# A change to a kernel

A Trainium2 kernel in raw Bass. Each change is traced through the code before it is run; then its result is given, and at the end why.

## The inputs

From the reference program:

~~~python
D_MODEL = 1024
BATCH = 1
SEQ = 256
DEPTH = 1
N_HEADS = 8
HEAD_DIM = 64
ATTN_WIDTH = N_HEADS * HEAD_DIM
ROPE_THETA = 10000.0
MOBA_BLOCK = 256
MOBA_TOPK = 3
Q_CHUNK = 64
SSM_GROUP_SIZE = 16
SSM_GROUPS = 32
SSM_WIDTH = SSM_GROUPS * SSM_GROUP_SIZE
SSM_STATE = 64
DT_MIN = 0.001
DT_MAX = 0.1
IN_WIDTH = SSM_WIDTH + 3 * ATTN_WIDTH + 2 * D_MODEL
N_EXPERTS = 32
TOP_K = 4
D_FF = D_MODEL
SWIGLU_ALPHA = 1.702
SWIGLU_LIMIT = 7.0
MOE_BLOCK = 128
NORM_EPS = 1e-6
NEG_INF = -1e30
DEPTH_2 = 2
NEG_INF_2 = -1e30
TINY = 1e-30
D_FF_2 = 2816
Q_BLOCK = 128
MLA_HEADS = 8
MLA_NOPE = 64
MLA_ROPE = 32
MLA_V = 64
MLA_Q_LORA = 256
MLA_KV_LORA = 128
GLA_HEADS = 4
GLA_DK = 64
GLA_DV = 128
GLA_GATE_RANK = 16
GLA_GATE_TAU = 16.0
GLA_CHUNK = 64
NSA_HEADS = 16
NSA_KV_GROUPS = 4
NSA_HEAD_DIM = 64
NSA_CMP_LEN = 32
NSA_CMP_STRIDE = 16
NSA_CMP_HIDDEN = 128
NSA_SEL_LEN = 64
NSA_TOP_N = 16
NSA_WINDOW = 512
NSA_Q_BLOCK = 64
NSA_FORCE_SCORE = 1e4
HY_IN = sum(HY_SPLITS)
def setup_inputs(seed=0):
    out = dict(first_inputs(seed))
    for name, value in second_inputs(seed + 1).items():
        if name != "x":
            out[name + "_2"] = value
    return out
def setup_inputs(seed=0):
    import zlib
    import numpy as np
    out = dict(_drawn_inputs(seed))
    spreads = {}
    factors = {'ffn_post_g': 3.179,
     'ssm_lam_re': 200.0,
     'b_gate': 8.0,
     'b_up': 8.0,
     'b_down': 8.0,
     'ffn_norm_2': 3.745,
     'mix_norm_2': 3.271,
     'mla_q_norm_2': 8.0,
     'mla_kv_norm_2': 8.0,
     'gla_b_a_2': 3.35,
     'gla_out_norm_2': 7.688,
     'nsa_pos_k_2': 21.42,
     'final_norm_2': 22.846,
     'nsa_pos_v_2': 23.142,
     'ssm_c_re': 4.657}
    for name, (base, spread) in spreads.items():
        noise = np.random.default_rng([zlib.crc32(name.encode()), seed]).standard_normal(out[name].shape)
        drawn = base * np.exp(spread * noise) if base else spread * noise
        out[name] = jnp.asarray(drawn.astype(out[name].dtype))
    for name, factor in factors.items():
        out[name] = (out[name] * factor).astype(out[name].dtype)
    return out
~~~

## The kernel

This version passes the check below. Parts that the changes do not touch are left out, as marked.

~~~python
from contextlib import ExitStack
import numpy as np
import concourse.bass as bass
from concourse import mybir
F32 = mybir.dt.float32
F32R = mybir.dt.float32r
BF16 = mybir.dt.bfloat16
I32 = mybir.dt.int32
ALU = mybir.AluOpType
ACT = mybir.ActivationFunctionType
AX_X = mybir.AxisListType.X
P = 128
S = 256
TT = S // P
D = 1024
# ... lines 16 to 19 left out
E = 32
# ... lines 21 to 28 left out
MOE_STEPS = 2
MOE_COLS = 512
MOE_PIECE = 4096
# ... lines 32 to 49 left out
HEADS, HD = 8, 64
MLA_H, MLA_NOPE, MLA_ROPE, MLA_V = 8, 64, 32, 64
MLA_QK = MLA_NOPE + MLA_ROPE
# ... lines 53 to 55 left out
NSA_H, NSA_G = 16, 4
CMP_LEN, CMP_STRIDE, CMP_HID = 32, 16, 128
N_CMP = (S - CMP_LEN) // CMP_STRIDE + 1
# ... lines 59 to 78 left out
    at, out = 0, {}
# ... lines 80 to 83 left out
PARAM_AT, PARAM_W = offsets(PARAMS)
CONST_AT, CONST_W = offsets(CONSTS)
ANGLE_AT, ANGLE_W = offsets([(n, w) for n, _, _, w in ANGLES])
# ... lines 87 to 109 left out
class Steps:
    def __init__(self, engine, sem):
        self.engine, self.sem, self.n = engine, sem, 0
    def mark(self, instruction):
        instruction.then_inc(self.sem, 1)
        self.n += 1
        return instruction
    def wait(self, at=None):
        self.engine.wait_ge(self.sem, self.n if at is None else at)
# ... lines 119 to 124 left out
        self.src, self.lo, self.width, self.slot, self.at, self.free, self.sem, self.landed = src, lo, width, slot, at, free, sem, landed
class Batch:
    def __init__(self, q, k, v, out, low=None, first=True, last=True, gate=None, cmp=None):
        self.q, self.k, self.v, self.out, self.low, self.first, self.last, self.gate, self.cmp = q, k, v, out, low, first, last, gate, cmp
# ... lines 129 to 181 left out
    before = list(order)
# ... lines 183 to 198 left out
    for at, j in enumerate(NSA_ORDER):
# ... lines 200 to 206 left out
def par(k, name, a=None, b=None):
    lo, hi = PARAM_AT[name]
    return k["params"][:, lo + (a or 0):(lo + b if b is not None else hi)]
def con(k, name, a=None, b=None):
    lo, hi = CONST_AT[name]
    return k["consts"][:, lo + (a or 0):(lo + b if b is not None else hi)]
def spread(ap, n):
    return ap.unsqueeze(1).to_broadcast([ap.shape[0], n, ap.shape[1]])
# ... lines 215 to 224 left out
    k["vs"].mark(dve.tensor_tensor(k["cond"][:, KT:2 * KT], k["cond"][:, 0:KT], k["cond"][:, 2 * KT:3 * KT], ALU.mult))
# ... lines 226 to 235 left out
    bank = k["ps"][(4, 0, 1)[g]]
# ... lines 237 to 246 left out
    bank = k["ps"][g]
    pe.wait_ge(it.sem, it.landed)
    for c in range(4):
        at = it.at + c * 512
        mm = pe.matmul(bank[32 * c:32 * c + 32, :], k["cond"][:, KT + kt:KT + kt + 1].to_broadcast([P, 32]), k["ring"][it.slot][:, at:at + 512], start=kt == 0, stop=kt == KT - 1)
    mm.then_inc(s["ada_ready"], 1)
def ada_vector(k, dve, g):
    s, vs = k["sig"], k["vs"]
    if g == 0:
        it, at = k["plan"]["ada2"], 2 * ADA_GROUP
    else:
        it = k["plan"][f"tail{g}"]
        at = it.at
        dve.wait_ge(it.sem, it.landed)
    r, bank = k["ada_r"][:, g, :], k["ps"][(4, 0, 1)[g]]
    bias, gain = (k["ring"][it.slot][:, at + i * 512:at + (i + 1) * 512] for i in range(2))
# ... lines 263 to 266 left out
    if plus:
        lo, hi = plus
        vs.mark(dve.scalar_tensor_tensor(out=r[lo:hi, :], in0=r[lo:hi, :], scalar=1.0, in1=gain[lo:hi, :], op0=ALU.add, op1=ALU.mult))
    if times:
        lo, hi = times
# ... lines 272 to 285 left out
    at = 4 * (kt % 4) + kt // 4
# ... lines 287 to 292 left out
    bank = wide_bank(g, c)
# ... lines 294 to 298 left out
def ada_wide_scalar(k, act, i):
    s = k["sig"]
    g, c = divmod(i, 4)
    bank = wide_bank(g, c)
    at = (2 + 2 * g) * D + c * 512
    act.wait_ge(s["wide_ready"], i + 1)
    act.activation(k["rows"][:, at:at + 512], k["ps"][bank][:, :], ACT.Copy).then_inc(s["wide_read"], 1)
def angles_vector(k, dve):
    s = k["sig"]
    vs = k["vs"]
# ... lines 309 to 311 left out
    for name, col, freq, w in ANGLES:
        lo, hi = ANGLE_AT[name]
# ... lines 314 to 324 left out
        vs.mark(dve.scalar_tensor_tensor(out=ang, in0=turns, scalar=-part, in1=ang, op0=ALU.mult, op1=ALU.add))
# ... lines 326 to 340 left out
def norm_stats_scalar(k, act, i):
    s = k["sig"]
    for t in range(TT):
        act.wait_ge(s["x_ready"], 2 * i + t + 1)
        act.activation(k["xn"][:, t, :], k["x"][:, t, :], ACT.Square, accum_out=k["ss"][:, t:t + 1]).then_inc(s["sumsq"], 1)
# ... lines 346 to 349 left out
def stream_squares_scalar(k, act, i):
    s = k["sig"]
    for t in range(TT):
        act.wait_ge(s["x_ready"], stream_at(i) + 3 + t)
        act.activation(k["xn"][:, t, :], k["x"][:, t, :], ACT.Square, accum_out=k["ss"][:, t:t + 1]).then_inc(s["sumsq"], 1)
# ... lines 355 to 357 left out
    s, vs = k["sig"], k["vs"]
# ... lines 359 to 417 left out
def norm_rows_vector(k, dve, i):
    s = k["sig"]
    vs = k["vs"]
# ... lines 421 to 425 left out
    for t in range(TT):
        dve.tensor_scalar(k["xn"][:, t, :], k["x"][:, t, :], k["ss"][:, 4 + t:5 + t], None, ALU.mult).then_inc(s["xn_ready"], 1)
# ... lines 428 to 454 left out
def project_tensor(k, pe, names, base, ncols, src, kts, start, part=None, banks=(0, 1, 2, 3), norm=None):
# ... lines 456 to 459 left out
    for at, m in enumerate(steps):
# ... lines 461 to 464 left out
        if kt == 0:
            pe.wait_ge(k["landed"][it.slot], it.landed)
            if u - len(banks) >= start:
                pe.wait_ge(s["proj_act"] if t == 0 else s["proj_dve"], (u - len(banks)) // 2 + 1)
# ... lines 469 to 477 left out
def project_read(k, eng, t, base, dsts, part=None, banks=(0, 1, 2, 3), norm=None):
    s = k["sig"]
    for j in part or range(len(dsts)):
        dst = dsts[j]
# ... lines 482 to 484 left out
        bank = k["ps"][banks[u % len(banks)]][:, 0:d.shape[1]]
        if norm is not None:
            eng.wait_ge(s["xn_ready"], 2 * norm + 2)
        scale = k["ss"][:, 4 + t:5 + t] if norm is not None else 1.0
        if t == 0:
            eng.activation(d, bank, ACT.Copy, scale=scale).then_inc(s["proj_act"], 1)
        elif norm is not None:
            eng.tensor_scalar(d, bank, scale, None, ALU.mult).then_inc(s["proj_dve"], 1)
# ... lines 493 to 501 left out
        self.names, self.ncols, self.base, self.norm, self.at, self.rooms, self.ready = names, ncols, base, norm, at, rooms, ready
# ... lines 503 to 514 left out
    for sem, at in e.ready(k, j, half):
# ... lines 516 to 564 left out
def rope_rotate(eng, steps, dst, src, nh, half, cos, sin, tmp):
# ... lines 566 to 568 left out
    lo, hi = src[:, :, 0:half], src[:, :, half:2 * half]
# ... lines 570 to 577 left out
def angle(k, table, name, p=P):
    lo, hi = ANGLE_AT[name]
    return table[0:p, lo:hi]
def ssm_prep_vector(k, dve):
    s, vs, w = k["sig"], k["vs"], k["ssm_small"]
# ... lines 583 to 603 left out
    s, vs, w = k["sig"], k["vs"], k["ssm_small"]
# ... lines 605 to 647 left out
def ssm_prep_scalar(k, act, part):
    s = k["sig"]
    n = SSM_TILES
    if part == 0:
        act.activation(k["ssm_small"][:, 0:n], par(k, "log_dt"), ACT.Exp).then_inc(s["ssm_prep_act"], 1)
        return
    act.wait_ge(s["ssm_prep_dve"], 1)
    act.activation(k["ssm_small"][:, 3 * n:4 * n], k["ssm_small"][:, n:2 * n], ACT.Exp).then_inc(s["ssm_prep_act"], 1)
# ... lines 656 to 658 left out
    s, vs, n = k["sig"], k["vs"], SSM_TILES
# ... lines 660 to 664 left out
        at = i * n + q * SSM_Q + jj
# ... lines 666 to 672 left out
        vs.mark(dve.scalar_tensor_tensor(out=a[:, jj, :], in0=time, scalar=state(6, jj), in1=b[:, jj, :], op0=ALU.mult, op1=ALU.subtract))
    vs.wait()
    for jj in range(SSM_Q):
        vs.mark(dve.scalar_tensor_tensor(out=a[:, jj, :], in0=time, scalar=state(7, jj), in1=a[:, jj, :], op0=ALU.mult, op1=ALU.add))
# ... lines 677 to 689 left out
def ssm_trig_scalar(k, act, q):
# ... lines 691 to 693 left out
    act.activation(k["table"][:, q, 1, :, :], a, ACT.Sin, scale=TURN).then_inc(s["trig_done"], 1)
    act.activation(k["table"][:, q, 0, :, :], b, ACT.Sin, scale=-TURN, bias=k["quarter"][:, 0:1]).then_inc(s["trig_done"], 1)
# ... lines 696 to 699 left out
    at = 4096 + 1024 * (i % 2)
# ... lines 701 to 704 left out
    s, vs = k["sig"], k["vs"]
# ... lines 706 to 715 left out
    s, vs = k["sig"], k["vs"]
# ... lines 717 to 726 left out
    s, vs = k["sig"], k["vs"]
# ... lines 728 to 757 left out
    lo = PARAM_AT["d_skip"][0]
# ... lines 759 to 788 left out
        j, at = divmod(m, 2 * KT)
# ... lines 790 to 796 left out
        lo = it.at + (kt % 4) * 512
# ... lines 798 to 844 left out
    k["vs"].mark(dve.tensor_tensor(y, y, k["ssm_sig"][:, b, :], ALU.mult))
# ... lines 846 to 857 left out
def turn_read(k, eng, jobs, base, parity):
    s = k["sig"]
    for j, (dst, n, cols, *gain) in enumerate(jobs):
# ... lines 861 to 865 left out
        if parity == 0:
            eng.activation(dst, src, ACT.Copy, scale=gain[0] if gain else 1.0).then_inc(s["heads_T_act"], 1)
        elif gain:
            eng.tensor_scalar(dst, src, gain[0], None, ALU.mult).then_inc(s["heads_T_dve"], 1)
        else:
            eng.tensor_copy(dst, src).then_inc(s["heads_T_dve"], 1)
# ... lines 872 to 876 left out
def turned_copy(k, eng, scalar, job, bank, ready):
# ... lines 878 to 881 left out
    if scalar:
        eng.activation(dst, src, ACT.Copy, scale=gain[0] if gain else 1.0).then_inc(s["heads_T_act"], 1)
    elif gain:
        eng.tensor_scalar(dst, src, gain[0], None, ALU.mult).then_inc(s["heads_T_dve"], 1)
    else:
        eng.tensor_copy(dst, src).then_inc(s["heads_T_dve"], 1)
# ... lines 888 to 901 left out
def attend_tensor(k, pe, batches, out_free=None, between=None, after=None, fill=None, single=False):
    s = k["sig"]
    fill = fill or {}
    mask, ident = k["mask_b"][:, 0, :], k["mask_b"][:, 1, :]
    def score(u):
        if u.n - u.first_n >= 3:
            pe.wait_ge(s["pT_copied"], u.n - 2)
        banks = [k["ps"][2 * (u.n % 3) + side] for side in range(2)]
        for lo, keys, t in ((0, P, 0), (P, S, 1)):
# ... lines 911 to 917 left out
        for side in range(2):
# ... lines 919 to 933 left out
        for side in range(2):
            pe.matmul(o[HD * side:HD * (side + 1), 0:S], u.v(side, 0), k["probT"][:, u.n % 2, side, 0:S], start=u.first, stop=False)
        for side in range(2):
# ... lines 937 to 941 left out
    score(batches[0])
    if between is not None:
        between()
    score(batches[1])
    for n, u in enumerate(batches):
        if n + 2 < len(batches):
            if ("score", n + 2) in fill:
                fill["score", n + 2]()
            score(batches[n + 2])
        if ("turn", n) in fill:
            fill["turn", n]()
        turn(u)
        if n >= 1:
            weigh(batches[n - 1])
        if after is not None and n in after:
            after[n]()
# ... lines 958 to 974 stand in the diff
        vs.mark(dve.tensor_scalar(st[:, 2, :, :], st[:, 2, :, :], TINY, None, ALU.max))
# ... lines 976 to 988 stand in the diff
        low_part(dve, u.low, k["ps"][6 + u.pair % 2][:, 0:S], u.out).then_inc(s["o_low"], 1)
    maxima(batches[0])
    maxima(batches[1])
    for n, u in enumerate(batches):
        normalise(u)
        if fill is not None and n in fill:
            fill[n]()
        if n + 2 < len(batches):
            maxima(batches[n + 2])
        if n >= 2 and batches[n - 2].last and u.low is not None:
            low(batches[n - 2])
    if batches[-1].low is not None:
        if ending is not None:
            ending()
# ... lines 1003 to 1018 stand in the diff
        act.wait_ge(s["pT_ready"], u.n + 1)
        b = 2 * (u.n % 3)
        act.activation(k["probT"][:, u.n % 2, :, :], k["banks"][:, b:b + 2, 0:3 * P], ACT.Copy).then_inc(s["pT_copied"], 1)
    def out(u):
        act.wait_ge(s["o_ready"], u.pair + 1)
        act.activation(u.out, out_bank(k, u, single)[:, 0:S], ACT.Copy).then_inc(s["o_copied"], 1)
    exps(batches[0])
    for n, u in enumerate(batches):
        if n + 1 < len(batches):
            exps(batches[n + 1])
        elif ending is not None:
            ending()
        turned_copy(u)
        if n >= 1 and batches[n - 1].last:
            out(batches[n - 1])
    out(batches[-1])
# ... lines 1035 to 1043 left out
def mla_batches(k):
    out = []
    for h in range(0, MLA_H, 2):
        out.append(Batch(
            q=lambda side, t, h=h: k["mqT"][0:MLA_QK, h + side, t * P:(t + 1) * P],
            k=lambda side, n, h=h: k["mkT"][0:MLA_QK, h + side, 0:n],
            v=lambda side, t, h=h: k["mkv"][:, t, (h + side) * P + MLA_NOPE:(h + side + 1) * P],
            out=k["cat_hi"][:, h // 2, :], low=k["cat_lo"][:, h // 2, :]))
    return attend_batches(out, 4, 4)
def nsa_batches(k):
    out = []
    for h in range(0, NSA_H, 2):
        g, at = h // (NSA_H // NSA_G), 3 * h
        for br, (kT, v) in enumerate(((k["ksT"], k["nkv"]), (k["kwT"], k["nwv"]))):
            quad = 32 * (h // 2 % 4)
            out.append(Batch(
                q=lambda side, t, h=h: k["nqT"][HD * side:HD * (side + 1), h // 2, t * P:(t + 1) * P],
# ... lines 1061 to 1067 stand in the diff
MERGE_AT = {name: i + 1 for i, name in enumerate(MERGE_SPLITS)}
def merge_item(p):
    return f"merge{p // 3}" if isinstance(p, int) else f"w_out{int(p[3:]) // 2}"
# ... lines 1071 to 1073 left out
    lo = merge_columns(p)
    return k["ring"][k["plan"][merge_item(p)].slot][:, lo:lo + 2048]
def merge_low(k, p):
    slot, lo = k["plan"][merge_item(p)].slot, merge_columns(p)
# ... lines 1078 to 1095 left out
def merge_split_low(k, dve, p):
    s = k["sig"]
    dve.wait_ge(s["in_w_hi"], MERGE_AT[p])
    low_part(dve, merge_low(k, p), merge_plain(k, p), merge_high(k, p)).then_inc(s["in_w_lo"], 1)
def rows_split_high(k, act, name, rows):
    act.activation(k[name + "_hi"][:, :, :], rows, ACT.Copy).then_inc(k["sig"]["in_w_hi"], 1)
def rows_split_low(k, dve, name, rows):
    s = k["sig"]
    dve.wait_ge(s["in_w_hi"], MERGE_AT[name])
    low_part(dve, k[name + "_lo"][:, :, :], rows, k[name + "_hi"][:, :, :]).then_inc(s["in_w_lo"], 1)
# ... lines 1106 to 1116 left out
def merge_part_tensor(k, pe, p):
    s = k["sig"]
    i, r = divmod(p, 3)
    rows = "m" if r < 2 else ("ys", "ya")[i % 2]
# ... lines 1121 to 1129 left out
    hi, lo = merge_high(k, p), merge_low(k, p)
# ... lines 1131 to 1194 left out
    s, vs = k["sig"], k["vs"]
# ... lines 1196 to 1207 left out
def mix_out_tensor(k, pe, half, t, c):
# ... lines 1209 to 1216 left out
    hi, lo = merge_high(k, f"out{2 * half + c}"), merge_low(k, f"out{2 * half + c}")
# ... lines 1218 to 1259 left out
def stream_split_low(k, dve):
    s = k["sig"]
    dve.wait_ge(s["in_w_hi"], MERGE_AT["hT"])
    low_part(dve, k["m_lo"][:, :, :], k["hT"][:, :, :], k["m_hi"][:, :, :]).then_inc(s["in_w_lo"], 1)
# ... lines 1264 to 1286 left out
        self.names, self.at, self.kts, self.base = names, at, kts, base
# ... lines 1288 to 1346 left out
def post_norm_scalar(k, act, sem, sem_at, src, done, base):
    s = k["sig"]
    for u in range(4):
        if sem is not None:
# ... lines 1351 to 1356 left out
def post_norm_vector(k, dve, src, done, base, row):
    s, vs = k["sig"], k["vs"]
# ... lines 1359 to 1362 left out
        vs.mark(dve.tensor_tensor(k["xn"][:, t, half * 512:(half + 1) * 512], src(half, t), g, ALU.mult))
# ... lines 1364 to 1373 left out
    for t in range(TT):
        dve.scalar_tensor_tensor(out=k["x"][:, t, :], in0=k["xn"][:, t, :], scalar=k["ss"][:, 4 + t:5 + t], in1=k["x"][:, t, :], op0=ALU.mult, op1=ALU.add).then_inc(s["x_ready"], 1)
# ... lines 1376 to 1384 left out
def moe_norm_vector(k, dve):
    s, vs = k["sig"], k["vs"]
# ... lines 1387 to 1390 left out
        vs.mark(dve.tensor_tensor(k["xn"][:, t, cols(half)], k["total"][:, t, cols(half)], k["rows"][:, 5 * D + half * 512:5 * D + (half + 1) * 512], ALU.mult))
    def added(t, half):
        dve.scalar_tensor_tensor(out=k["x"][:, t, cols(half)], in0=k["xn"][:, t, cols(half)], scalar=k["ss"][:, 4 + t:5 + t], in1=k["x"][:, t, cols(half)], op0=ALU.mult, op1=ALU.add).then_inc(s["x_ready"], 1)
# ... lines 1394 to 1411 left out
        self.n, self.p, self.at, self.width, self.light = n, p, at, width, width == 32
# ... lines 1413 to 1425 left out
        self.at = {e.v: e for e in events}
# ... lines 1427 to 1507 left out
    at = 16 + 4 * (kt % 4) + kt // 4
    return k["fcol"][:, at:at + 1]
def router_shift(k, kt):
    at = 2 + 4 * (kt % 4) + kt // 4
# ... lines 1512 to 1518 left out
    lo = PARAM_AT["router_w"][0]
    act.wait_ge(s["gcol_done"], 2)
    for kt in range(KT):
        ins = act.activation(k["wr"][:, kt * E:(kt + 1) * E], k["params"][:, lo + kt * E:lo + (kt + 1) * E], ACT.Copy, scale=router_gain(k, kt))
# ... lines 1523 to 1525 left out
    lo = PARAM_AT["router_w"][0]
# ... lines 1527 to 1529 left out
def router_stats_scalar(k, act):
    s = k["sig"]
    for t in range(TT):
        act.wait_ge(s["x_ready"], 2 + t + 1)
        act.activation(k["xn"][:, t, :], k["x"][:, t, :], ACT.Square, accum_out=k["ss"][:, t:t + 1]).then_inc(s["sumsq"], 1)
# ... lines 1535 to 1542 left out
    s, vs = k["sig"], k["vs"]
# ... lines 1544 to 1559 left out
def token_rows_vector(k, dve, t, part):
    s, vs = k["sig"], k["vs"]
    xn = k["xn"][:, t, :]
    if part == 0:
        vs.mark(dve.scalar_tensor_tensor(out=xn, in0=k["x"][:, t, :], scalar=k["ss"][:, 4 + t:5 + t], in1=k["rows"][:, 4 * D:5 * D], op0=ALU.mult, op1=ALU.mult))
    else:
        vs.wait()
        dve.tensor_tensor(xn, xn, k["rows"][:, 3 * D:4 * D], ALU.add).then_inc(s["xn_ready"], 1)
# ... lines 1568 to 1591 left out
    bank = k["ps"][6]
# ... lines 1593 to 1598 left out
    bank = k["ps"][5]
# ... lines 1600 to 1608 left out
    for kind, rows in enumerate((k["place"], k["wtok"])):
# ... lines 1610 to 1624 left out
def router_vector(k, dve):
    s, vs = k["sig"], k["vs"]
# ... lines 1627 to 1631 left out
        vs.mark(dve.scalar_tensor_tensor(out=lg[:, t, :], in0=k["ps"][6][:, t * E:(t + 1) * E], scalar=k["ss"][:, 4 + t:5 + t], in1=k["router_c"][:, :], op0=ALU.mult, op1=ALU.add))
    vs.wait()
    for t in range(TT):
        vs.mark(dve.max(out=k["top8"][:, t, :], in_=lg[:, t, :]))
# ... lines 1636 to 1646 left out
    vs.mark(dve.scalar_tensor_tensor(out=k["level"][:, :, :], in0=cum, scalar=TOP_K + 0.5, in1=k["level"][:, :, :], op0=ALU.is_lt, op1=ALU.mult))
# ... lines 1648 to 1653 left out
    vs.mark(dve.scalar_tensor_tensor(out=k["keys"][0:w, :], in0=k["ps"][6][0:w, 2 * E:3 * E], scalar=float(E), in1=con(k, "tie_row")[0:w, :], op0=ALU.mult, op1=ALU.add))
    vs.mark(dve.scalar_tensor_tensor(out=k["counts"][0:w, 1:2], in0=k["ps"][7][0:w, 0:1], scalar=float(E), in1=con(k, "tie_col")[0:w, :], op0=ALU.mult, op1=ALU.add))
# ... lines 1656 to 1665 left out
        vs.mark(dve.scalar_tensor_tensor(out=k["place"][:, t, :], in0=k["ps"][5][:, t * E:(t + 1) * E], scalar=1.0, in1=k["chosen"][:, t, :], op0=ALU.add, op1=ALU.mult))
# ... lines 1667 to 1679 left out
        ins = dve.tensor_scalar(k["wtok"][:, t, :], k["wtok"][:, t, :], k["stat"][:, 0, 6 + t:7 + t], None, ALU.mult)
# ... lines 1681 to 1683 left out
    dve.tensor_reduce(k["crowded"][0:1, :], k["most"][0:1, :], AX_X, ALU.max).then_inc(s["router_dve"], 1)
# ... lines 1685 to 1693 left out
def bias_split_vector(k, dve):
    s, vs = k["sig"], k["vs"]
    lo, hi = slice(E, 2 * E), slice(2 * E, 3 * E)
# ... lines 1697 to 1707 left out
    dve.tensor_copy(parts[hi, :], r[hi, :]).then_inc(s["moe_bias"], 1)
# ... lines 1709 to 1718 left out
def router_scalar(k, act):
    s = k["sig"]
    act.wait_ge(s["router_dve"], ROUTER_DVE["router_in"])
    for t in range(TT):
        act.activation(k["wexp"][:, t, :], k["logits"][:, t, :], ACT.Exp, bias=k["stat"][:, 0, 2 + t:3 + t]).then_inc(s["router_exp"], 1)
# ... lines 1724 to 1778 left out
def moe_tensor(k, pe, sweep, part="whole"):
# ... lines 1780 to 1789 left out
    def gate_up(e, between):
        v, u = e.v, e.unit
        q, n = u.n // 2, u.width
        bank = k["ps"][v % 2]
        at = u.n % 2 * MOE_SLOTS
        x = k["xeT"][:, q % 2, :, at:at + n]
        tiles = [(i, h) for i in ((0, 1) if u.light else (e.i,)) for h in range(2)]
# ... lines 1797 to 1830 left out
        bank = k["ps"][2 + u.n % 2]
# ... lines 1832 to 1916 left out
        ins = dve.tensor_tensor(total, total, k["ps"][base + half][:, :], ALU.add)
# ... lines 1918 to 1949 left out
        bank = k["ps"][v % 2]
# ... lines 1951 to 1957 left out
        ms.mark(dve.scalar_tensor_tensor(out=k["moe_up"][:, :], in0=k["moe_up"][:, :], scalar=1.0, in1=k["moe_gate"][:, :], op0=ALU.add, op1=ALU.mult))
# ... lines 1959 to 1988 left out
def moe_scalar(k, act, sweep, part="whole", ends=False):
# ... lines 1990 to 2005 left out
    def sigmoid(e):
# ... lines 2007 to 2010 left out
        act.activation(k["moe_sg"][:, :], k["moe_gate"][:, :], ACT.Sigmoid, scale=ALPHA).then_inc(s["moe_sig"], 1)
# ... lines 2012 to 2174 left out
def ffn_vector(k, dve, q, gain):
    s, vs = k["sig"], k["vs"]
# ... lines 2177 to 2179 left out
    def swiglu(m):
        n = base + m
        banks = [k["ps"][2 * (n % 2) + t] for t in range(TT)]
# ... lines 2183 to 2224 left out
    dve.scalar_tensor_tensor(out=x, in0=k["ps"][4 + 2 * half + t][:, :], scalar=0.5, in1=x, op0=ALU.mult, op1=ALU.add).then_inc(s["x_ready"], 1)
# ... lines 2226 to 2235 left out
def ffn_scalar(k, act, q, gain, following=None):
# ... lines 2237 to 2288 left out
def final_vector(k, dve):
    s, vs = k["sig"], k["vs"]
# ... lines 2291 to 2301 left out
    def finish(t):
# ... lines 2303 to 2305 left out
        dve.tensor_scalar(k["xn"][:, t, :], k["xn"][:, t, :], k["ss"][:, 4 + t:5 + t], None, ALU.mult).then_inc(s["xn_ready"], 1)
# ... lines 2307 to 2398 left out
def lora_read(k, eng, parity, t):
    s = k["sig"]
    for i in range(parity, 4, 2):
        eng.wait_ge(s["lora_ready"], 4 * t + i + 1)
        dst = k["mq"][:, t, i * 384:(i + 1) * 384] if i < 2 else k["mkv"][:, t, (i - 2) * 512:(i - 1) * 512]
        src = lora_bank(k, 4 * t + i)[:, 0:dst.shape[1]]
        if parity == 0:
            eng.activation(dst, src, ACT.Copy).then_inc(s["lora_act"], 1)
        else:
            eng.tensor_copy(dst, src).then_inc(s["lora_dve"], 1)
def mla_rows(k, eng, steps, t, done, tmp):
# ... lines 2410 to 2413 left out
    q = k["mq"][:, t, :].rearrange("p (h x) -> p h x", h=MLA_H)
    rope_rotate(eng, steps, q[:, :, MLA_NOPE:MLA_QK], q[:, :, MLA_NOPE:MLA_QK], MLA_H, MLA_ROPE // 2, cos, sin, tmp)
# ... lines 2416 to 2421 left out
    steps.mark(eng.tensor_copy(full[:, :, MLA_NOPE:MLA_QK], spread(kr, MLA_H)))
    steps.wait()
    eng.drain().then_inc(done, 1)
def mla_turn_jobs(k):
    jobs, reads = [], []
# ... lines 2427 to 2433 stand in the diff
    return k["ps"][6 + h % 2][:, at:at + P]
def gla_gate_tensor(k, pe):
# ... lines 2436 to 2515 left out
def gla_state_vector(k, dve):
# ... lines 2517 to 2519 left out
    for hh in range(2):
        dve.wait_ge(s["gla_A"], hh + 1)
        dve.tensor_tensor(k["AT"][:, hh, :, :], k["ps"][6 + hh][:, :].rearrange("p (n i) -> p n i", n=4), spread(con(k, "gla_mask"), 4), ALU.mult).then_inc(s["gla_A_read"], 1)
# ... lines 2523 to 2553 left out
def gla_soft_scalar(k, act):
    s = k["sig"]
    act.wait_ge(s["gla_abs"], 1)
    act.activation(k["gla"][:, :, :], k["gla"][:, :, :], ACT.Exp, scale=-1.0).then_inc(s["gla_soft"], 1)
    act.wait_ge(s["gla_soft"], 1)
    act.activation(k["gla"][:, :, :], k["gla"][:, :, :], ACT.Ln, bias=1.0).then_inc(s["gla_soft"], 1)
def gla_exp_scalar(k, act):
    s = k["sig"]
    act.wait_ge(s["gla_arg"], 2)
    act.activation(k["ge"][:, 0, :, :], k["gd"][:, :, :], ACT.Exp).then_inc(s["gla_exp"], 1)
    act.activation(k["ge"][:, 1, :, :], k["gd"][:, :, :], ACT.Exp, scale=-1.0).then_inc(s["gla_exp"], 1)
    act.activation(k["ge"][:, 2, :, :], k["gb"][:, :, :], ACT.Exp).then_inc(s["gla_exp"], 1)
    act.activation(k["gdec"][:, :, :], k["gb"][:, :, CHUNK - 1:S:CHUNK], ACT.Exp).then_inc(s["gla_exp"], 1)
# ... lines 2567 to 2599 left out
def gla_turn_jobs(k):
    jobs = [[(k["rsig2"][:, t, (2 * b + c) * P:(2 * b + c + 1) * P], P, (2 * c + t) * P) for c in range(2) for t in range(TT)] for b in range(2)]
    reads = [[k[part][:, 4 + 2 * b:6 + 2 * b, :].rearrange("p a b -> p (a b)") for part in ("cat_hi", "cat_lo")] for b in range(2)]
# ... lines 2603 to 2607 left out
def gla_turned_scalar(k, act):
    s = k["sig"]
    for b in range(2):
        act.wait_ge(s["heads_T"], HY_T + 15 + b)
        act.activation(gla_turn_jobs(k)[1][b][0], k["ps"][4 + b][:, :], ACT.Copy).then_inc(s["heads_T_act"], 1)
def gla_turned_vector(k, dve):
    s = k["sig"]
    for b in range(2):
        dve.wait_ge(s["heads_T_act"], HY_HALF + 7 + b + 1)
        hi, lo = gla_turn_jobs(k)[1][b]
        low_part(dve, lo, k["ps"][4 + b][:, :], hi).then_inc(s["heads_T_dve"], 1)
# ... lines 2619 to 2626 left out
def nsa_query_rows(k, eng, steps, t, done, tmp):
    cos, sin = angle(k, k["cos"], f"b{t}"), angle(k, k["sin"], f"b{t}")
    rope_rotate(eng, steps, k["xn"][:, t, :].rearrange("p (h x) -> p h x", h=NSA_H), k["nq"][:, t, :].rearrange("p (h x) -> p h x", h=NSA_H),
                NSA_H, HD // 2, cos, sin, tmp)
    eng.drain().then_inc(done, 1)
def nsa_key_rows(k, eng, steps, t, w, done, tmp):
    cos, sin = angle(k, k["cos"], f"b{t}"), angle(k, k["sin"], f"b{t}")
    kd = k["kd"][:, t, w, :, :, :]
    rows = (k["nkv"], k["nwv"])[w]
    rope_rotate(eng, steps, kd[:, :, 0, :], rows[:, t, 0:NSA_G * HD].rearrange("p (h x) -> p h x", h=NSA_G), NSA_G, HD // 2, cos, sin, tmp)
# ... lines 2637 to 2640 left out
    pe.wait_ge(k["sig"]["heads_T_act"] if j % 2 == 0 else k["sig"]["heads_T_dve"], NSA_HALF + j // 2 + 1)
def nsa_turn_read(k, eng, j, bank):
# ... lines 2643 to 2654 stand in the diff
def gates_tensor(k, pe):
    s = k["sig"]
# ... lines 2657 to 2663 left out
def cmp_blocks_tensor(k, pe):
# ... lines 2665 to 2667 left out
    for n in range(CMP_LEN):
        for c in range(2):
            lo = 64 * c
            mm = pe.matmul(k["ps"][4 + c][:, 0:NSA_G * N_CMP], w[lo:lo + HD, n * CMP_HID:(n + 1) * CMP_HID], k["blk"][lo:lo + HD, n, :, :].rearrange("p a b -> p (a b)"),
# ... lines 2672 to 2735 left out
def cmp_heads_vector(k, dve):
# ... lines 2737 to 2743 left out
    kc = k["kcmp"][0:N_CMP, :, :, :]
    rope_rotate(dve, vs, kc[:, :, 0, :], k["kcr"][0:N_CMP, :].rearrange("p (h x) -> p h x", h=NSA_G), NSA_G, HD // 2,
                angle(k, k["cos"], "e", N_CMP), angle(k, k["sin"], "e", N_CMP), k["tmp_dve"])
    dve.tensor_copy(kc[:, :, 1, :], kc[:, :, 0, :]).then_inc(s["cmp_k"], 1)
def cmp_turn_vector(k, dve):
    s, vs = k["sig"], k["vs"]
    dve.wait_ge(s["cmp_kT"], 1)
    keys = k["ps"][7][:, 0:NSA_G * N_CMP].rearrange("p (g n) -> p g n", g=NSA_G)
    vs.mark(dve.tensor_copy(k["kcmpT"][0:HD, :, 0, :], keys[0:HD, :, :]))
    vs.mark(dve.tensor_copy(k["kcmpT"][HD:2 * HD, :, 1, :], keys[HD:2 * HD, :, :]))
    vs.wait()
    dve.drain().then_inc(s["cmp_kT_read"], 1)
def cmp_weights_vector(k, dve):
    s, vs = k["sig"], k["vs"]
    dve.wait_ge(s["cmp_score"], 1)
# ... lines 2759 to 2766 stand in the diff
    vs.wait()
    for t in range(TT):
        dve.tensor_tensor(k["cp"][:, t, :, 0:N_CMP], k["cp"][:, t, :, 0:N_CMP], spread_last(k["cs"][:, t, :], N_CMP), ALU.subtract).then_inc(s["cmp_arg"], 1)
    dve.wait_ge(s["cmp_exp"], 2)
    for t in range(TT):
        vs.mark(dve.tensor_tensor(k["cp"][:, t, :, 0:N_CMP], k["cp"][:, t, :, 0:N_CMP], spread(one[:, t * N_CMP:(t + 1) * N_CMP], NSA_H), ALU.mult))
    vs.wait()
    for t in range(TT):
        vs.mark(dve.tensor_reduce(k["cs"][:, t, :], k["cp"][:, t, :, 0:N_CMP], AX_X, ALU.add))
# ... lines 2776 to 2781 left out
    vs.mark(dve.tensor_tensor(k["cs"][:, :, :], k["cs"][:, :, :], k["gates"][:, :, 0:48:3], ALU.mult))
    vs.wait()
    for t in range(TT):
        dve.tensor_tensor(k["cp"][:, t, :, 0:N_CMP], k["cp"][:, t, :, 0:N_CMP], spread_last(k["cs"][:, t, :], N_CMP), ALU.mult).then_inc(s["cmp_p"], 1)
# ... lines 2786 to 2795 left out
def cmp_hidden_scalar(k, act):
    s = k["sig"]
    act.wait_ge(s["cmp_h"], 1)
    for c in range(2):
        act.activation(k["hidT"][:, c, :], k["ps"][4 + c][:, 0:NSA_G * N_CMP], ACT.Sigmoid).then_inc(s["cmp_sig"], 1)
def cmp_exp_scalar(k, act):
    s = k["sig"]
    for t in range(TT):
        act.wait_ge(s["cmp_arg"], t + 1)
        act.activation(k["cp"][:, t, :, 0:N_CMP], k["cp"][:, t, :, 0:N_CMP], ACT.Exp).then_inc(s["cmp_exp"], 1)
def program(nc, src, out):
    ctx = ExitStack()
    with ctx:
        def sem(name):
            return ctx.enter_context(nc.semaphore(name))
# ... lines 2811 to 2816 left out
        k["banks"] = ctx.enter_context(nc.psum_tensor("bank", [P, 8, 512], F32))
# ... lines 2818 to 3017 left out
        for name, shape in (("kcvT", [P, 4, S]), ("blk", [P, CMP_LEN, NSA_G, N_CMP]), ("hidT", [P, 2, NSA_G * N_CMP]), ("hid_v", [P, NSA_G, 2, 16]), ("kcr", [P, S]), ("kcmp", [P, NSA_G, 2, HD]),
                            ("kcmpT", [P, NSA_G, 2, N_CMP])):
# ... lines 3020 to 3022 left out
        for name, shape in (("prob", [P, 2, 2, 3 * P]), ("probT", [P, 2, 2, 3 * P])):
# ... lines 3024 to 3032 left out
        lo = PARAM_AT["mix_g"][0]
        for q in range(2):
# ... lines 3035 to 3041 stand in the diff
        def _(sp):
            def stream(items):
                for it in items:
                    if it.free is not None:
# ... lines 3046 to 3075 left out
            for t in range(TT):
                sp.wait_ge(k["sig"]["xn_ready"], 2 * 8 + t + 1)
                sp.dma_start(out.rearrange("o (t p) d -> p (o t) d", p=P)[:, t, :], k["xn"][:, t, :]).then_inc(k["sig"]["stored"], 16)
            sp.wait_ge(k["sig"]["stored"], 16 * TT)
        @block.scalar
        def _(act):
# ... lines 3082 to 3114 left out
            turn_read(f, act, qk_reads, 0, 0)
            act.wait_ge(s["rows_dve"], 2)
# ... lines 3117 to 3123 stand in the diff
            post_norm_scalar(f, act, s["out_ready"], (1, 2, 3, 4), mix_bank, s["post_square"], 0)
            router_stats_scalar(f, act)
# ... lines 3126 to 3153 left out
            hy_read(second, act, 0, 3)
            gla_silu_scalar(second, act, 0)
            out_weights_high(second, act, HY_OUT, 0)
# ... lines 3157 to 3163 stand in the diff
            ffn_weights_high(k, act, 1, 0, 1)
            ffn_scalar(k, act, 1, gain["ffn", 1])
# ... lines 3166 to 3176 left out
            cmp_exp_scalar(third, act)
            nsa_read(third, act, 0, 4)
# ... lines 3179 to 3185 stand in the diff
            ffn_weights_high(k, act, 3, 0, 1)
            ffn_scalar(k, act, 3, gain["ffn", 3])
# ... lines 3188 to 3190 left out
        def _(dve):
            s = k["sig"]
            for each in (k, f, second, third):
                each["vs"] = Steps(dve, s["step_dve"]) if each is k else k["vs"]
# ... lines 3195 to 3217 left out
            for t in range(TT):
                dve.wait_ge(*((s["proj_act"], 3) if t == 0 else (s["proj_dve"], 3)))
                rope_rotate(dve, k["vs"], k["xn"][:, t, :].rearrange("p (h x) -> p h x", h=16), f["qk"][:, t, :].rearrange("p (h x) -> p h x", h=16), 16, 32,
                            angle(k, k["cos"], f"a{t}"), angle(k, k["sin"], f"a{t}"), f["tmp_dve_mix"])
                dve.drain().then_inc(s["rows_dve"], 1)
# ... lines 3223 to 3229 stand in the diff
            router_stats_vector(f, dve)
            router_vector(f, dve)
# ... lines 3232 to 3265 left out
            gla_norm_vector(second, dve)
            hy_read(second, dve, 1, 3)
# ... lines 3268 to 3274 stand in the diff
            ffn_weights_low(k, dve, 1, 0, 0)
            out_add_vector(second, dve, 4, 2)
# ... lines 3277 to 3306 left out
            cmp_shares_vector(third, dve)
            out_weights_low(third, dve, NSA_OUT, 0)
            nsa_read(third, dve, 1, 4)
# ... lines 3310 to 3316 stand in the diff
            ffn_weights_low(k, dve, 3, 0, 0)
            out_add_vector(third, dve, 8, 2)
# ... lines 3319 to 3454 left out
def expert_pieces(gate, up, down_):
# ... lines 3456 to 3458 left out
    rows = down_.reshape(n, MOE_STEPS, 4, P, D).transpose(0, 1, 3, 2, 4).reshape(n, MOE_STEPS, P, MOE_PIECE)
# ... lines 3460 to 3496 left out
def layout(a):
# ... lines 3498 to 3531 left out
    rows = lambda v: np.repeat(v.reshape(4, 512), 32, axis=0)
# ... lines 3533 to 3571 left out
def kernel(**inputs):
# ... lines 3573 to 3576 left out
    src = {n: nc.dram_tensor(f"in_{n}", v.shape, mybir.dt.from_np(v.dtype), kind="ExternalInput").ap() for n, v in arrays.items()}
# ... lines 3578 to 3581 left out
~~~

## The check

Each version is built for the chip and then run in the instruction-level simulator with its race detector on. The run must end, and the outputs must be finite and agree with the reference within bounds. A version can fail by a data race, a semaphore race, a deadlock, NaN or inf, wrong values, a read of memory that it has not written, or a refusal by the build. The simulator fills memory that was never written with NaN and refuses most reads of bytes that still belong to an earlier tile.

## Change 1, to the kernel above

~~~diff
--- before.py
+++ after.py
@@ -958,17 +958,15 @@
     if "weigh" in fill:
         fill["weigh"]()
     weigh(batches[-1])
-def attend_vector(k, dve, batches, scale, ending=None, fill=None):
+def attend_vector(k, dve, batches, ending=None, fill=None):
     s, vs = k["sig"], k["vs"]
     def maxima(u):
         b = u.n % 3
         st = k["att"][:, b, :, :, :]
         banks = k["banks"][:, 2 * b:2 * b + 2, :]
         dve.wait_ge(s["score_ready"], u.n + 1)
-        vs.mark(dve.tensor_reduce(st[:, 0, 0, :], banks[:, :, 0:P], AX_X, ALU.max))
-        vs.mark(dve.tensor_reduce(st[:, 0, 1, :], banks[:, :, P:3 * P], AX_X, ALU.max))
-        vs.wait()
-        dve.tensor_scalar(st[:, 1, :, :], st[:, 0, :, :], -scale, None, ALU.mult).then_inc(s["negmax"], 1)
+        dve.tensor_reduce(st[:, 1, 0, :], banks[:, :, 0:P], AX_X, ALU.max, negate=True).then_inc(s["negmax"], 1)
+        dve.tensor_reduce(st[:, 1, 1, :], banks[:, :, P:3 * P], AX_X, ALU.max, negate=True).then_inc(s["negmax"], 1)
     def normalise(u):
         st = k["att"][:, u.n % 3, :, :, :]
         dve.wait_ge(s["exp_done"], u.n + 1)
@@ -976,13 +974,13 @@
         vs.wait()
         vs.mark(dve.reciprocal(st[:, 3, :, :], st[:, 2, :, :]))
         vs.wait()
-        if u.gate is not None:
-            vs.mark(dve.tensor_tensor(st[:, 3, :, :], st[:, 3, :, :], u.gate, ALU.mult))
-            vs.wait()
         for side in range(2):
             for t, (lo, hi) in enumerate(((0, P), (P, 3 * P))):
                 p = k["prob"][:, u.n % 2, side, lo:hi]
-                ins = dve.tensor_scalar(p, p, st[:, 3, t, side:side + 1], None, ALU.mult)
+                if u.gate is not None:
+                    ins = dve.tensor_scalar(p, p, st[:, 3, t, side:side + 1], u.gate(side, t), ALU.mult, ALU.mult)
+                else:
+                    ins = dve.tensor_scalar(p, p, st[:, 3, t, side:side + 1], None, ALU.mult)
         ins.then_inc(s["p_norm"], 1)
     def low(u):
         dve.wait_ge(s["o_copied"], u.pair + 1)
@@ -1003,16 +1001,16 @@
         for u in batches[-2:]:
             if u.last:
                 low(u)
-def attend_scalar(k, act, batches, scale, ending=None, single=False):
+def attend_scalar(k, act, batches, ending=None, single=False):
     s = k["sig"]
     def exps(u):
         st = k["att"][:, u.n % 3, :, :, :]
-        act.wait_ge(s["negmax"], u.n + 1)
         if u.n - u.first_n >= 2:
             act.wait_ge(s["pT_ready"], u.n - 1)
-        for side in range(2):
-            for t, (lo, hi) in enumerate(((0, P), (P, 3 * P))):
-                ins = act.activation(k["prob"][:, u.n % 2, side, lo:hi], k["ps"][2 * (u.n % 3) + side][:, lo:hi], ACT.Exp, bias=st[:, 1, t, side:side + 1], scale=scale,
+        for t, (lo, hi) in enumerate(((0, P), (P, 3 * P))):
+            act.wait_ge(s["negmax"], 2 * u.n + t + 1)
+            for side in range(2):
+                ins = act.activation(k["prob"][:, u.n % 2, side, lo:hi], k["ps"][2 * (u.n % 3) + side][:, lo:hi], ACT.Exp, bias=st[:, 1, t, side:side + 1],
                                      accum_out=st[:, 2, t, side:side + 1])
         ins.then_inc(s["exp_done"], 1)
     def turned_copy(u):
@@ -1061,7 +1059,7 @@
                 k=lambda side, n, g=g, kT=kT: kT[HD * side:HD * (side + 1), g, 0:n],
                 v=lambda side, t, g=g, v=v: v[:, t, NSA_G * HD + g * HD:NSA_G * HD + (g + 1) * HD],
                 out=k["cat_hi"][:, h // 2, :], low=k["cat_lo"][:, h // 2, :], first=br == 0, last=br == 1,
-                gate=k["gates"][:, :, at + 1 + br:at + 5 + br:3],
+                gate=lambda side, t, at=at, br=br: k["gates"][:, t, at + 3 * side + 1 + br:at + 3 * side + 2 + br],
                 cmp=(k["vcmp"][quad:quad + 32, h // 8, :], k["cpT"][quad:quad + 32, h // 8, :]) if br == 1 else None))
     return attend_batches(out, 8, 8)
 MERGE_SPLITS = ["hT", 0, 1, "ys", 2, 3, "ya", *range(4, 12), *(f"out{i}" for i in range(4))]
@@ -2427,7 +2425,7 @@
     for rows, dst in ((k["mq"], k["mqT"]), (k["mk"], k["mkT"])):
         for b in range(4):
             jobs.append([(rows[:, t, h * MLA_QK:(h + 1) * MLA_QK], MLA_QK, ((h - 2 * b) * 2 + t) * P) for h in (2 * b, 2 * b + 1) for t in range(TT)])
-            reads.append((dst[0:MLA_QK, 2 * b:2 * b + 2, :].rearrange("p a b -> p (a b)"), MLA_QK, 2 * S))
+            reads.append((dst[0:MLA_QK, 2 * b:2 * b + 2, :].rearrange("p a b -> p (a b)"), MLA_QK, 2 * S, *([MLA_QK ** -0.5] if rows is k["mq"] else [])))
     return jobs, reads
 def gla_rows(k, t, h):
     at = (2 * t + h // 2) * P
@@ -2643,12 +2641,12 @@
     turned_copy(k, eng, j % 2 == 0, nsa_turn_jobs(k)[1][j], bank, NSA_T + j + 1)
 def nsa_turn_jobs(k):
     jobs, reads = [], []
-    def four(tile, dst, tiles):
+    def four(tile, dst, tiles, *gain):
         for b in range(tiles // 2):
             jobs.append([(tile(2 * b + c, t), P, (2 * c + t) * P) for c in range(2) for t in range(TT)])
-            reads.append((dst[:, 2 * b:2 * b + 2, :].rearrange("p a b -> p (a b)"), P, 2 * S))
+            reads.append((dst[:, 2 * b:2 * b + 2, :].rearrange("p a b -> p (a b)"), P, 2 * S, *gain))
     four(lambda c, t: k["kcv"][:, t, c * P:(c + 1) * P], k["kcvT"], 4)
-    four(lambda c, t: k["xn"][:, t, c * P:(c + 1) * P], k["nqT"], 8)
+    four(lambda c, t: k["xn"][:, t, c * P:(c + 1) * P], k["nqT"], 8, HD ** -0.5)
     four(lambda c, t: k["kd"][:, t, 0, c, :, :].rearrange("p a b -> p (a b)"), k["ksT"], 4)
     four(lambda c, t: k["kd"][:, t, 1, c, :, :].rearrange("p a b -> p (a b)"), k["kwT"], 4)
     return jobs, reads
@@ -2759,8 +2757,7 @@
     add, one = con(k, "cmp_add"), con(k, "cmp_one")
     for t in range(TT):
         sc = k["ps"][6][:, t * NSA_H * N_CMP:(t + 1) * NSA_H * N_CMP].rearrange("p (h n) -> p h n", h=NSA_H)
-        vs.mark(dve.scalar_tensor_tensor(out=k["cp"][:, t, :, 0:N_CMP], in0=sc, scalar=HD ** -0.5, in1=spread(add[:, t * N_CMP:(t + 1) * N_CMP], NSA_H),
-                                         op0=ALU.mult, op1=ALU.add))
+        vs.mark(dve.tensor_tensor(k["cp"][:, t, :, 0:N_CMP], sc, spread(add[:, t * N_CMP:(t + 1) * N_CMP], NSA_H), ALU.add))
     vs.wait()
     for t in range(TT):
         vs.mark(dve.tensor_reduce(k["cs"][:, t, :], k["cp"][:, t, :, 0:N_CMP], AX_X, ALU.max))
@@ -3035,7 +3032,7 @@
             gain["mix", q] = k["params"][:, lo + q * KT:lo + (q + 1) * KT]
         moba, mla, nsa = moba_batches(f), mla_batches(second), nsa_batches(third)
         qk_jobs = [[(k["xn"][:, t, (2 * b + c) * P:(2 * b + c + 1) * P], P, (2 * c + t) * P) for c in range(2) for t in range(TT)] for b in range(4)]
-        qk_reads = [(f["qkT"][:, 2 * b:2 * b + 2, :].rearrange("p a b -> p (a b)"), P, 2 * S) for b in range(4)]
+        qk_reads = [(f["qkT"][:, 2 * b:2 * b + 2, :].rearrange("p a b -> p (a b)"), P, 2 * S, *([HD ** -0.5] if b < 2 else [])) for b in range(4)]
         qkv_dst = [f["qk"][:, :, 0:512], f["qk"][:, :, 512:1024], f["v"]]
         mix_bank = lambda half, t: k["ps"][4 + 2 * half + t][:, :]
         @block.sync
@@ -3117,7 +3114,7 @@
             merge_split_high(f, act, 1)
             for i in (6, 7):
                 ada_wide_scalar(f, act, i)
-            attend_scalar(f, act, moba, HD ** -0.5, single=True)
+            attend_scalar(f, act, moba, single=True)
             merge_scalar(f, act)
             sqrt_table_scalar(f, act)
             router_weights_scalar(f, act)
@@ -3157,7 +3154,7 @@
             gla_squares_scalar(second, act)
             gla_silu_scalar(second, act, 1)
             mla_turn_read(second, act, 0)
-            attend_scalar(second, act, mla, MLA_QK ** -0.5, lambda: gla_turned_scalar(second, act))
+            attend_scalar(second, act, mla, lambda: gla_turned_scalar(second, act))
             out_weights_high(second, act, HY_OUT, 1)
             act.wait_ge(s["out_ready"], 5)
             ffn_weights_high(k, act, 1, 0, 0)
@@ -3179,7 +3176,7 @@
             nsa_turn_read(third, act, 6, 5)
             out_weights_high(third, act, NSA_OUT, 0)
             nsa_turn_read(third, act, 8, 0)
-            attend_scalar(third, act, nsa, HD ** -0.5)
+            attend_scalar(third, act, nsa)
             out_weights_high(third, act, NSA_OUT, 1)
             act.wait_ge(s["out_ready"], 9)
             ffn_weights_high(k, act, 3, 0, 0)
@@ -3223,7 +3220,7 @@
             ssm_gate_vector(f, dve, 0)
             turn_read(f, dve, qk_reads, 0, 1)
             ssm_gate_vector(f, dve, 1)
-            attend_vector(f, dve, moba, HD ** -0.5, fill={1: lambda: stream_split_low(f, dve), 2: lambda: merge_split_low(f, dve, 0)})
+            attend_vector(f, dve, moba, fill={1: lambda: stream_split_low(f, dve), 2: lambda: merge_split_low(f, dve, 0)})
             merge_vector(f, dve)
             bias_split_vector(f, dve)
             post_norm_vector(f, dve, mix_bank, s["post_square"], 0, 2)
@@ -3268,7 +3265,7 @@
             gla_silu_vector(second, dve, 1)
             gla_out_vector(second, dve)
             mla_turn_read(second, dve, 1)
-            attend_vector(second, dve, mla, MLA_QK ** -0.5, lambda: gla_turned_vector(second, dve))
+            attend_vector(second, dve, mla, lambda: gla_turned_vector(second, dve))
             out_weights_low(second, dve, HY_OUT, 1)
             for u in range(2):
                 out_add_vector(second, dve, 4, u)
@@ -3310,7 +3307,7 @@
             dve.wait_ge(s["proj_dve"], NSA_BASE // 2 + 5)
             nsa_key_rows(third, dve, k["vs"], 1, 1, s["rows_dve"], k["tmp_dve"])
             nsa_turn_read(third, dve, 9, 1)
-            attend_vector(third, dve, nsa, HD ** -0.5)
+            attend_vector(third, dve, nsa)
             out_weights_low(third, dve, NSA_OUT, 1)
             for u in range(2):
                 out_add_vector(third, dve, 8, u)
~~~

### Trace

1. The hunks in order.
 - `maxima`: two `tensor_reduce` into `st[:, 1, t, :]` with `negate=True`, one `negmax` increment each; the marks, a `vs.wait()` and the scaling op go.
 - `normalise`: the separate gate multiply and its wait go; the gate becomes a second scalar of the `tensor_scalar` on `prob`.
 - `exps`: the t loop becomes outer, the `negmax` wait is per t, and `scale` goes.
 - `nsa_batches`: `gate` becomes a function of side and t.
 - `mla_turn_jobs`, `nsa_turn_jobs`, `qk_reads`: q copies receive a gain.
 - `cmp_weights_vector`: scale removed from the compressed score.
 - Callers drop the scale argument.

2. Do all callers agree with the new signatures? `attend_scalar(second, act, mla, lambda: ...)` places the lambda in `ending`, and so does `attend_vector(second, dve, mla, lambda: ...)`. MoBA passes `single=True` and `fill=` by name. The NSA calls pass nothing more. All six calls fit.

3. Are the `negmax` values right across the three attentions? The old wait was `u.n + 1` on a semaphore shared by all, with `attend_batches(out, 4, 4)` for MLA and `(out, 8, 8)` for NSA. The printed counts give MoBA n = 0..3, MLA 4..7 and NSA 8..23. Unit n adds 2 after 2n earlier increments. For n=0 the waits are 1 and 2; for n=4 they are 9 and 10; for n=23 they are 47 and 48, the final total. VectorE is FIFO and the increments come from it alone, so value 2n+1 belongs to the first reduce. No count is unreachable, and ScalarE waits in rising order.

4. Is a result read before it is written? For t=0, `bias=st[:, 1, 0, side]` comes from the reduce that raises 2n+1. For t=1, `st[:, 1, 1, side]` comes from the one that raises 2n+2. Each reduce takes [128, 2, 128] or [128, 2, 256] and yields [128, 2], matching the slice. Slot n%3 is rewritten by `maxima(n+3)`, issued after `normalise(n+1)` waited for `exp_done` n+2, so ScalarE's bias reads of unit n are over. The data in `att` is ordered.

5. Which orders went with the removed `vs.wait()`? Inside `normalise` a `vs.wait()` still stands after the TINY maximum and after the reciprocal, before `st[:, 3]` is used. The gate is no longer written into `st[:, 3]`, so its lost wait guarded nothing that remains. The new reduces have no reader on VectorE. That closes the same-engine hazard.

6. Does the gate address the same element? Before: columns `at+1+br` and `at+4+br`, axis t kept, multiplied into `st[:, 3, t, side]`. Now: `gates[:, t, at+3*side+1+br]`, one column wide. With h=14, side=1, br=1: at=42, column 47, the last of 48. `at` and `br` are bound by defaults, so the lambda does not see the loop's final values. Two [P, 1] scalars must share a dtype, as the Trainium skill's VectorE page states; the declarations of `att` and `gates` are left out, so this stays undecided by the print.

7. Is every scale carried once? MoBA q is 512 columns, four tiles, so b = 0 and 1 receive 0.125 and the k reads receive none. MLA receives 96**-0.5 only for `mq` rows. NSA `nqT` receives 0.125 and the keys none. `turn_read` and `turned_copy` both apply `gain[0]` in the ScalarE and VectorE branches. The compressed score drops its own 0.125; the matmul filling bank 6 is left out, but `nqT` is the printed turned query. The mask is now added without a later scale, so it is only stronger by a factor of 8 to 10. Exp of a masked key stays 0. Values agree up to rounding.

8. Which PSUM banks do the two engines touch, and when? `banks = k["banks"][:, 2 * b:2 * b + 2, :]`, so unit 0 reads banks 0 and 1, unit 1 banks 2 and 3, unit 2 banks 4 and 5. The first reduce reads columns 0:128 of both banks, the second columns 128:384 of the same two. A bank holds 512 fp32, so both column ranges lie in one bank, across all four quadrants.

9. What orders ScalarE against the second reduce? Previously the sole increment of `negmax` sat on an op after a `vs.wait()` on both reduces, so no exp touched banks 0 and 1 while VectorE did. Now unit 0 runs thus: `score_ready` reaches 1; VectorE reduces 0:P and raises `negmax` to 1; VectorE goes on to the second reduce over 2 x 256 elements per partition. ScalarE's `act.wait_ge(s["negmax"], 2 * u.n + t + 1)` is `>= 1` for t=0, which passes. The activation for side 0 reads `k["ps"][0][:, 0:128]` and then side 1 reads `k["ps"][1][:, 0:128]`. Nothing between these and the second reduce orders them; the wait for 2 comes only before t=1.

10. Could another wait close it? The `pT_ready` wait is skipped for the first two units and concerns earlier units anyway. The matmuls' `score_ready` precedes both engines. The second reduce lasts about 512 cycles at 1x, so the t=0 exps start inside it. The Trainium skill's PSUM page counts VectorE and ScalarE on one bank and quadrant as a collision, reads against reads and disjoint columns included, with wrong data for colliding readers. The pattern recurs for every unit, for example n=8 on banks 4 and 5, n=23 on banks 4 and 5.

11. Does a plain data race join it? The exp output is `prob`, and its accumulator output is `st[:, 2, ...]`, neither read by the reduce. The following score into the same banks comes after `pT_copied`, behind `exp_done`, behind `negmax` 2n+2, so both reduces have ended. Only the read-read bank overlap remains.

12. Weighing. Counts, scales, gate indices and slot reuse close. The unordered access of ScalarE t=0 and VectorE t=1 to one bank is present from the first attention unit on an ordinary schedule. The remaining doubt is whether the simulator's detector reports two reads of disjoint columns; if it does not, values should agree. The forecast is a PSUM bank conflict at the first MoBA unit.

Verdict before the run: it fails with a data race (chance of passing: 42 in 100).

### Result

The version failed with a data race.

~~~text
PsumBankConflict: PSUM bank conflict (core 0): Activation READ(bank) and the earlier DVE READ(bank) both use PSUM bank 0, partitions 0-31, and nothing orders them: the earlier instruction is DVE instruction #289 and engine Activation is only synchronized with DVE instructions through #288.
Prior Instruction I-12412 : DVE TensorReduce out=[dt.float32@att_set+6:[[48, 128], [1, 2]]] in=[dt.float32@bank_set+128:[[4096, 128], [512, 2], [1, 256]]] op=AluOpType.max axis=AxisListType.X negate=True  update:S[negmax]++1
Current Instruction I-7857 : ACT Activation wait:S[negmax]>=1 out=[dt.float32@prob_set:[[1536, 128], [1, 128]], dt.float32@att_set+8:[[48, 128], [1, 1]]] in=[dt.float32@bank_set:[[4096, 128], [1, 128]], dt.float32@att_set+4:[[48, 128], [1, 1]], 1, 0] func=ActivationFunctionType.Exp 
~~~

## Trying a fix

Step 9 found this: Activation's `S[negmax]>=1` covers DVE #288, not #289, the `bank_set+128` reduce, while both read bank 0. Each exp must follow both reduces; waiting once for `2 * u.n + 2` supplies that for every unit and keeps the negated maxima.

~~~diff
--- before.py
+++ after.py
@@ -1008,6 +1008,6 @@
         if u.n - u.first_n >= 2:
             act.wait_ge(s["pT_ready"], u.n - 1)
+        act.wait_ge(s["negmax"], 2 * u.n + 2)
         for t, (lo, hi) in enumerate(((0, P), (P, 3 * P))):
-            act.wait_ge(s["negmax"], 2 * u.n + t + 1)
             for side in range(2):
                 ins = act.activation(k["prob"][:, u.n % 2, side, lo:hi], k["ps"][2 * (u.n % 3) + side][:, lo:hi], ACT.Exp, bias=st[:, 1, t, side:side + 1],
~~~

Unit 0 now waits for 2, so its first exp follows both reduces of banks 0 and 1; unit 23 waits for 48, which is still reached. VectorE's next reduces use other banks under `u.n % 3`. No deadlock arises, since both increments precede any VectorE wait for `exp_done` of that unit. What remains is a hidden fault in the gate scalar's dtype or in the scales, whose declarations are partly left out. Chance of passing: 88 in 100.

The patched version passed the check.

The run confirms that one wait for `2 * u.n + 2` removes the bank conflict and that the check finds no second fault behind it; the patched version was not run on a chip. The patch cures the fault and adds no needless order. It gives up the early start of the t=0 exps beside the second reduce, while negated maxima, gains and the gate scalar stay. The first reduce's increment is still counted but is no longer waited for alone.

## Why change 1 failed

The rule that decides the case is on the PSUM page of the Trainium skill: two different engines must not be in one bank and quadrant unordered, two reads and disjoint columns included. Before the change, `vs.wait()` on both reduces ahead of the single `negmax` increment protected these lines.

On a chip. A chip would be harmed where the accesses overlap: the skill measured ScalarE read with VectorE read raising `PSUM_COLLISION` and giving wrong data. The failing version on a chip: not run.

The trace in hindsight. The forecast was right, and steps 8 to 10 decided it. Step 3 took MoBA's n = 0..3 from the MLA and NSA arguments, since the MoBA batches are left out. Step 11's chain from `exp_done` to `pT_copied` through `turn` rests on left-out lines, but the printed order of `exps` before `turned_copy` on ScalarE gives the same order. Step 11 is too broad in another point: `score` skips its wait for `pT_copied` while `u.n - u.first_n` is below 3, so what orders the first scores of MLA and NSA after the reads of the attention before them is in left-out lines. Step 6's open dtype doubt is settled for the checker: the patched version keeps the gate as second scalar. It also keeps the moved gains, so step 7's scale reasoning stands within the check's bounds. The doubt in step 12, whether the detector reports two reads of disjoint columns, is settled by the message: it does.

To carry over. When one completion increment is split so that another engine may start after the first of several PSUM accesses, check whether the later ones touch a bank and quadrant that the other engine then uses; disjoint columns and read against read do not excuse the overlap.
